# A change to a kernel

A Trainium2 kernel in Tile for eight cores. Each change is traced through the code before it is run; then its result is given, and at the end why.

## The inputs

From the reference program:

~~~python
D_MODEL = 1024
BATCH = 1
SEQ = 1024
DEPTH = 1
CHUNK = 64
MEM_LEN = 256
CONV_DIM = D_MODEL
CONV_WIDTH = 3
SB_HEADS = 16
SB_HEAD_DIM = 64
SB_DIM = SB_HEADS * SB_HEAD_DIM
SB_BLOCK = 128
X_HEADS = 4
X_HEAD_DIM = 256
X_DIM = X_HEADS * X_HEAD_DIM
N_BRANCH = 3
D_FF = 4 * D_MODEL
EPS = 1e-6
IN_SPLITS = [CONV_DIM, CONV_DIM, CONV_DIM, SB_DIM, SB_DIM, SB_DIM, X_DIM, N_BRANCH * D_MODEL]
IN_COLS = int(sum(IN_SPLITS))
kernel_name = "hybrid_conv_stickbreaking_memxattn_block"
_drawn_inputs = setup_float32
def setup_float32(seed: int = 0) -> dict:
    key = jax.random.key(0)
    ks = jax.random.split(key, 20)
    f32 = jnp.float32
    def nrm(k, shape, fan_in):
        return jax.random.normal(k, shape, f32) * (fan_in ** -0.5)
    def gain(k, shape):
        return 1.0 + 0.02 * jax.random.normal(k, shape, f32)
    L = DEPTH
    return {
        "x": jax.random.normal(ks[0], (BATCH, SEQ, D_MODEL), f32),
        "mem": jax.random.normal(ks[1], (BATCH, MEM_LEN, D_MODEL), f32),
        "g_mix": gain(ks[2], (L, D_MODEL)),
        "g_mem": gain(ks[3], (L, D_MODEL)),
        "w_in": nrm(ks[4], (L, D_MODEL, IN_COLS), D_MODEL),
        "conv_w": nrm(ks[5], (L, CONV_WIDTH, CONV_DIM), CONV_WIDTH),
        "w_conv_out": nrm(ks[6], (L, CONV_DIM, D_MODEL), CONV_DIM),
        "w_sb_out": nrm(ks[7], (L, SB_DIM, D_MODEL), SB_DIM),
        "q_norm_g": gain(ks[8], (L, X_HEAD_DIM)),
        "k_norm_g": gain(ks[9], (L, X_HEAD_DIM)),
        "w_mem_kv": nrm(ks[10], (L, D_MODEL, 2 * X_DIM), D_MODEL),
        "w_x_out": nrm(ks[11], (L, X_DIM, D_MODEL), X_DIM),
        "w_out": nrm(ks[12], (L, D_MODEL, D_MODEL), D_MODEL),
        "g_mlp": gain(ks[13], (L, D_MODEL)),
        "w_up": nrm(ks[14], (L, D_MODEL, D_FF), D_MODEL),
        "w_down": nrm(ks[15], (L, D_FF, D_MODEL), D_FF),
    }
def setup_float32(seed=0):
    import zlib
    import numpy as np
    out = dict(_drawn_inputs(seed))
    spreads = {}
    factors = {'g_mix': 2.896, 'g_mem': 8.0, 'q_norm_g': 8.0, 'k_norm_g': 8.0, 'g_mlp': 12.154}
    for name, (base, spread) in spreads.items():
        noise = np.random.default_rng([zlib.crc32(name.encode()), seed]).standard_normal(out[name].shape)
        drawn = base * np.exp(spread * noise) if base else spread * noise
        out[name] = __import__('jax').numpy.asarray(drawn.astype(out[name].dtype))
    for name, factor in factors.items():
        out[name] = (out[name] * factor).astype(out[name].dtype)
    return out
def setup_inputs():
    return {k: jnp.asarray(v).astype(jnp.bfloat16) for k, v in setup_float32(0).items()}
~~~

## The kernel

This version passes the check below.

~~~python
import concourse.bass as bass
import concourse.tile as tile
from concourse import mybir
from concourse.masks import make_identity
BF = mybir.dt.bfloat16
F16 = mybir.dt.float16
F32 = mybir.dt.float32
ACT = mybir.ActivationFunctionType
ALU = mybir.AluOpType
AX = mybir.AxisListType
GROUPS = [list(range(8))]
EPS = 1e-6
ZMAX = 44.0
NBIG = 15
NBIG2 = 3
FILL = [(1, 1), (1, 1), (1, 1), (1, 1), (1, 1), (1, 1)] + [(2, 1)] * 8
def input_shard_spec():
    eight = ("core_a", "core_b", "hbm")
    return {
        "w_mem_kv": (None, None, eight),
        "conv_w": (None, None, eight),
        "x": (None, eight, None),
    }
def kernel(tc, ins, outs):
    nc = tc.nc
    ENG = mybir.EngineType
    with tc.manual_schedule(engines={ENG.PE, ENG.Activation, ENG.DVE, ENG.Pool, ENG.SP}):
        _kernel(tc, nc, ins, outs)
def _kernel(tc, nc, ins, outs):
    x = ins["x"][0]
    mem = ins["mem"][0]
    w_in = ins["w_in"][0]
    out = outs[0][0]
    chain = []
    def after(d, first):
        tc.add_manual_dep(
            d.ins, first.ins.name,
            mybir.DependencyInfo(mybir.DependencyClass.Sync, mybir.DependencyReason.DATA),
            reason="pace the loads",
        )
    pace = [3]
    def load(depth=0, **dma):
        d = nc.sync.dma_start(**dma)
        depth = depth or pace[0]
        if len(chain) >= depth:
            after(d, chain[-depth])
        chain.append(d)
    with (
        tc.tile_pool(name="const", bufs=1) as const,
        tc.tile_pool(name="keep", bufs=1) as keep,
        tc.tile_pool(name="wbig", bufs=NBIG) as wbig,
    ):
        psum_cm = tc.tile_pool(name="psum", bufs=1, space=bass.MemoryType.PSUM)
        psum = psum_cm.__enter__()
        def ps(name, shape=(128, 512), dt=F32, tag="ps", bufs=3):
            return psum.tile(list(shape), dt, tag=tag, name=name, bufs=bufs)
        def slot(name, pool=wbig):
            return pool.tile([128, 4096], BF, tag="w", name=name)
        def whalf(t, src, h):
            src = src.rearrange("(k p) n -> p k n", p=128)
            v = t[:].rearrange("p (k n) -> p k n", k=4)
            for q in range(2):
                load(out=v[:, 2 * q : 2 * q + 2, :], in_=src[:, 4 * h + 2 * q : 4 * h + 2 * q + 2, :])
            return v
        def wdown(t, i, h):
            src = ins["w_down"][0][:, 256 * i : 256 * i + 256].rearrange("(k p) n -> p k n", p=128)
            v = t[:].rearrange("p (k n) -> p k n", k=16)
            for q in range(2):
                load(out=v[:, 8 * q : 8 * q + 8, :], in_=src[:, 16 * h + 8 * q : 16 * h + 8 * q + 8, :])
            return v
        kvall = slot("kvall")[:].rearrange("p (r f) -> p r f", r=8)
        wt = {}
        wt["w_x_out"] = [slot(f"w_x_out{h}") for h in range(2)]
        hT = [slot(f"hT{h}")[:].rearrange("p (r k t) -> p r k t", r=8, k=4) for h in range(2)]
        for nm in ("w_conv_out", "w_sb_out", "w_out"):
            wt[nm] = [slot(f"{nm}{h}") for h in range(2)]
        pa_cm = tc.tile_pool(name="pha", bufs=1)
        pa = pa_cm.__enter__()
        p0_cm = tc.tile_pool(name="p0", bufs=1)
        p0 = p0_cm.__enter__()
        warm = p0.tile([128, 512], BF, name="warm")
        nc.vector.memset(warm[:], 0.0)
        pwarm = ps("pwarm")
        def spin(n, cols=512):
            for _ in range(n):
                nc.tensor.matmul(pwarm[:, 0:cols], warm[:, 0:128], warm[:, 0:cols], start=True, stop=True)
        memt = [p0.tile([128, 1024], BF, name=f"memt{i}") for i in range(2)]
        nc.scalar.dma_start(out=memt[0][:], in_=mem[0:128, :])
        nc.scalar.preload_act_table_set("natural_log_exp_and_others")
        xown = p0.tile([128, 1024], BF, name="xown")
        load(out=xown[:], in_=x)
        vga = const.tile([16, 128], BF, name="vga")
        for i, nm in enumerate(("g_mix", "g_mem")):
            nc.sync.dma_start(out=vga[8 * i : 8 * i + 8, :], in_=ins[nm].rearrange("o (k p) -> (o k) p", p=128))
        load(out=memt[1][:], in_=mem[128:256, :])
        wkv = p0.tile([128, 8, 256], BF, name="wkv")
        load(out=wkv[:], in_=ins["w_mem_kv"][0].rearrange("(k p) n -> p k n", p=128))
        sp_id = nc.sync.partition_id()
        wg = {}
        def load_win(name, group, parts=1):
            t = pa.tile([128, 8, 128], BF, tag="win", name="w_" + name, bufs=7)
            n = 8 // parts
            for i in range(parts):
                load(
                    out=t[:, n * i : n * i + n],
                    in_=w_in[128 * n * i : 128 * n * i + 128 * n, bass.ds(sp_id * 128 + group * 1024, 128)].rearrange(
                        "(k p) n -> p k n", p=128
                    ),
                )
            wg[name] = t
        load_win("q", 3)
        load_win("k", 4, 2)
        k_loads = chain[-2:]
        load_win("v", 5)
        ident = const.tile([128, 128], BF, name="ident")
        make_identity(nc, ident[:])
        vec = const.tile([15, 128], BF, name="vec")
        epsc = const.tile([128, 1], F32, name="epsc")
        nc.vector.memset(epsc[:], EPS)
        onesb = const.tile([128, 1], BF, name="onesb")
        nc.vector.memset(onesb[:], 1.0)
        tri = const.tile([128, 128], F16, name="tri")
        ones = const.tile([128, 128], F16, name="ones")
        msk = const.tile([128, 128], F32, name="msk")
        nc.vector.memset(ones[:], -1.0)
        nc.vector.memset(msk[:], ZMAX)
        gmix = const.tile([128, 16], F32, name="gmix")
        vcol = const.tile([128, 15], F32, name="vcol")
        gqk = const.tile([128, 2], F32, name="gqk")
        def rstd_of(pool, ss, n, width, name):
            r = pool.tile([128, width], F32, tag="rstd", name=name, bufs=4)
            nc.scalar.activation(out=r[:], in_=ss, func=ACT.Ln, scale=1.0 / n, bias=epsc[:])
            nc.scalar.activation(out=r[:], in_=r[:], func=ACT.Exp, scale=-0.5)
            return r
        ox = keep.tile([128, 8, 128], BF, name="ox")
        xoT = keep.tile([128, 8, 128], BF, name="xoT")
        mg = keep.tile([128, 8, 128], F32, name="mg")
        names = ("h0", "h1", "kv", "q", "g2", "u", "g0", "g1", "s")
        recv = {n: keep.tile([128, 8, 128], BF, name="recv_" + n)[:] for n in names[3:]}
        recv["kv"] = kvall
        for h in range(2):
            recv[f"h{h}"] = hT[h].rearrange("p r k t -> p r (k t)")
        qT = pa.tile([128, 1024], BF, name="qT")
        kT = pa.tile([128, 1024], BF, name="kT")
        vt = pa.tile([128, 8, 128], BF, name="vt")
        pay = pa.tile([128, 512], BF, name="pay")
        cc_cm = tc.collective(
            replica_groups=GROUPS, shared_outs=[recv[n] for n in names], sems=len(names) + 1, stream="a"
        )
        cc = cc_cm.__enter__()
        nc.gpsimd.dma_start(out=vec[8:10, :], in_=ins["q_norm_g"].rearrange("o (k p) -> (o k) p", p=128))
        nc.gpsimd.dma_start(out=vec[10:12, :], in_=ins["k_norm_g"].rearrange("o (k p) -> (o k) p", p=128))
        nc.gpsimd.dma_start(out=vec[0:8, :], in_=ins["g_mlp"].rearrange("o (k p) -> (o k) p", p=128))
        nc.gpsimd.dma_start(out=vec[12:15, :], in_=ins["conv_w"][0])
        def exchange(n, src, **how):
            sem = cc.sems[names.index(n)]
            local = cc.sems[-1] if n in ("h0", "h1") else None
            inc = cc.remote_dma_broadcast_einops(recv[n], src, remote_sem=sem, local_sem=local, **how)
            cc.wait_inc(sem, inc, acquire=[recv[n]])
        def a2a(n, src):
            exchange(n, src[:], rearrange="R P S F -> S P R F")
        spin(12, 256)
        pga = ps("pga", (128, 16), BF)
        nc.tensor.transpose(pga[:], vga[:], ident[0:16, 0:16])
        def stats(src, ss):
            junk = p0.tile([128, 1024], BF, tag="junk", name="junk", bufs=1)
            nc.scalar.activation(out=junk[:], in_=src[:], func=ACT.Square, accum_out=ss)
        def transp(src, dst, g, ks=range(8), tag="z"):
            pt = ps("pt", (128, 8, 128), BF, tag=tag, bufs=2 if tag == "z" else 3)
            for i, k in enumerate(ks):
                nc.tensor.transpose(pt[:, i, :], src[:, k * 128 : k * 128 + 128], ident[:])
            n = len(ks)
            if g is None:
                nc.scalar.activation(out=dst, in_=pt[:, 0:n, :], func=ACT.Copy)
            else:
                return nc.vector.tensor_tensor(
                    out=dst, in0=pt[:, 0:n, :], in1=g.unsqueeze(2).to_broadcast([128, n, 128]), op=ALU.mult
                )
        memT = p0.tile([128, 8, 256], BF, name="memT")
        mss = p0.tile([128, 2], F32, name="mss")
        oss = p0.tile([128, 2], F32, name="oss")
        orst = p0.tile([128, 1], F32, name="orst")
        ajunk = p0.tile([128, 1024], BF, name="ajunk")
        cut = 640
        nc.scalar.activation(out=ajunk[:, 0:cut], in_=xown[:, 0:cut], func=ACT.Square, accum_out=oss[:, 0:1])
        nc.vector.scalar_tensor_tensor(
            out=ajunk[:, cut:1024], in0=xown[:, cut:1024], scalar=1.0, in1=xown[:, cut:1024],
            op0=ALU.mult, op1=ALU.mult, accum_out=oss[:, 1:2],
        )
        nc.vector.tensor_scalar(
            out=oss[:, 1:2], in0=oss[:, 1:2], scalar1=1.0 / 1024, scalar2=EPS, op0=ALU.mult, op1=ALU.add
        )
        nc.vector.tensor_copy(out=gmix[:], in_=pga[:])
        nc.scalar.activation(out=orst[:], in_=oss[:, 0:1], func=ACT.Ln, scale=1.0 / 1024, bias=oss[:, 1:2])
        nc.scalar.activation(out=orst[:], in_=orst[:], func=ACT.Exp, scale=-0.5)
        hn = [p0.tile([128, 512], BF, name=f"hn{h}") for h in range(2)]
        hown = p0.tile([128, 8, 128], BF, name="hown")
        spin(16, 64)
        for h in range(2):
            nc.vector.tensor_scalar(
                out=hn[h][:], in0=xown[:, 512 * h : 512 * h + 512], scalar1=orst[:], scalar2=None, op0=ALU.mult
            )
        for h in range(2):
            pt = ps("pt", (128, 4, 128), BF, tag="z", bufs=2)
            for k in range(4):
                nc.tensor.transpose(pt[:, k, :], hn[h][:, k * 128 : k * 128 + 128], ident[:])
            if h == 0:
                t = nc.vector.tensor_tensor(
                    out=hown[:, 0:4, :], in0=pt[:], in1=gmix[:, 0:4].unsqueeze(2).to_broadcast([128, 4, 128]),
                    op=ALU.mult,
                )
                after(k_loads[0], t)
                for i in range(2):
                    stats(memt[i], mss[:, i : i + 1])
            else:
                for k in range(4):
                    nc.scalar.activation(
                        out=hown[:, 4 + k, :], in_=pt[:, k, :], func=ACT.Copy, scale=gmix[:, 4 + k : 5 + k]
                    )
            exchange(
                f"h{h}", hown[:, 4 * h : 4 * h + 4, :].rearrange("p k t -> p (k t)"), repeat="R P F -> S P R F"
            )
        nc.gpsimd.affine_select(
            out=tri[:], in_=ones[:], compare_op=ALU.is_ge, fill=0.0, base=0,
            pattern=[[-1, 128]], channel_multiplier=1,
        )
        nc.gpsimd.affine_select(
            out=msk[:], in_=msk[:], compare_op=ALU.is_gt, fill=-30000.0, base=0,
            pattern=[[1, 128]], channel_multiplier=-1,
        )
        load_win("xq", 6)
        for nm, g in (("ch", 0), ("cb", 1), ("cc", 2), ("g2", 9), ("g0", 7)):
            load_win(nm, g)
        W = {}
        W["w_x_out"] = [whalf(wt["w_x_out"][h], ins["w_x_out"][0], h) for h in range(2)]
        load_win("g1", 8)
        for nm in ("w_conv_out", "w_sb_out", "w_out"):
            W[nm] = [whalf(wt[nm][h], ins[nm][0], h) for h in range(2)]
        def wup_half(i, h, pool=wbig):
            return whalf(slot(f"wup{i}_{h}", pool), ins["w_up"][0][:, i * 1024 : i * 1024 + 1024], h)
        pace[0] = 2
        wup = [[wup_half(i, h) for h in range(2)] for i in range(4)]
        wdn = [[wdown(slot("wdn0_0"), 0, 0)], [], [], []]
        for i in range(2):
            t = transp(memt[i], memT[:, :, i * 128 : i * 128 + 128], gmix[:, 8:16], tag="z" if i else "ps")
        after(k_loads[1], t)
        rm = rstd_of(p0, mss[:], 1024, 2, "rm")
        pk = ps("pk", (128, 2, 256))
        buf = p0.tile([128, 2, 512], BF, name="buf")
        kvf = p0.tile([128, 2, 256], F32, name="kvf")
        kss = p0.tile([128, 2], F32, name="kss")
        kj = p0.tile([128, 256], BF, name="kj")
        for i in range(2):
            for k in range(8):
                nc.tensor.matmul(
                    pk[:, i, :], memT[:, k, i * 128 : i * 128 + 128], wkv[:, k, :], start=(k == 0), stop=(k == 7)
                )
            if i == 0:
                transp(xown, xoT[:], None)
        pv = ps("pv", (128, 15), BF)
        nc.tensor.transpose(pv[:, 0:15], vec[:], ident[0:15, 0:15])
        nc.vector.tensor_copy(out=vcol[:], in_=pv[:, 0:15])
        nc.vector.scalar_tensor_tensor(
            out=gqk[:], in0=vcol[:, 8:10], scalar=1.0 / 16.0, in1=vcol[:, 10:12], op0=ALU.mult, op1=ALU.mult
        )
        for i in range(2):
            nc.vector.tensor_scalar(
                out=kvf[:, i, :], in0=pk[:, i, :], scalar1=rm[:, i : i + 1], scalar2=None, op0=ALU.mult
            )
            nc.scalar.activation(out=kj[:], in_=kvf[:, i, :], func=ACT.Square, accum_out=kss[:, i : i + 1])
        nc.gpsimd.tensor_copy(out=buf[:, 1, :], in_=kvf[:].rearrange("p a b -> p (a b)"))
        rk = rstd_of(p0, kss[:], 256, 2, "rk")
        kn = p0.tile([128, 2, 256], BF, name="kn")
        for i in range(2):
            nc.vector.tensor_scalar(
                out=kn[:, i, :], in0=kvf[:, i, :], scalar1=rk[:, i : i + 1], scalar2=None, op0=ALU.mult
            )
        dv_id = nc.vector.partition_id()
        def kv_tail():
            pkt = ps("pkt", (128, 2, 256), BF)
            for i in range(2):
                for d in range(2):
                    nc.tensor.transpose(pkt[:, d, i * 128 : i * 128 + 128], kn[:, i, d * 128 : d * 128 + 128], ident[:])
            for d in range(2):
                nc.vector.tensor_scalar(
                    out=buf[:, 0, d * 256 : d * 256 + 256], in0=pkt[:, d, :], scalar1=gqk[:, d : d + 1],
                    scalar2=None, op0=ALU.mult,
                )
            nc.vector.tensor_copy(
                out=pay[:], in_=buf[:].rearrange("p a b -> p (a b)")[:, bass.ds((dv_id // 4) * 512, 512)]
            )
            cc.wait_inc(
                cc.sems[-1], 2 * nc.gpsimd.remote_dma_broadcast_local_sem_inc, acquire_for_writing=[hown[:]],
                block_collective=True,
            )
            exchange("kv", pay[:], repeat="R P F -> S P R F")
        def proj(name, j, done, p=None):
            p = ps("p_" + name)[:] if p is None else p
            def part(a):
                for k in range(4):
                    nc.tensor.matmul(
                        p.rearrange("p (r t) -> p r t", r=4), wg[name][:, 4 * a + k, :],
                        hT[a][:, 4 * j : 4 * j + 4, k, :], start=(a + k == 0), stop=(a + k == 4),
                    )
            part(0)
            yield
            part(1)
            done(p)
            yield
        pq = ps("p_q", (128, 2, 512), tag="z", bufs=2)
        def q_proj(j):
            def q_done(p):
                if j == 1:
                    nc.scalar.activation(out=qT[:, 0:512], in_=pq[:, 0, :], func=ACT.Copy, scale=0.125)
                    nc.vector.tensor_scalar(
                        out=qT[:, 512:1024], in0=pq[:, 1, :], scalar1=0.125, scalar2=None, op0=ALU.mult
                    )
            yield from proj("q", j, q_done, pq[:, j, :])
        def k_proj(j):
            def k_done(p):
                nc.vector.tensor_copy(out=kT[:, j * 512 : j * 512 + 512], in_=p[:])
            yield from proj("k", j, k_done)
        def v_proj(j):
            move = (lambda o, i: nc.scalar.activation(out=o, in_=i, func=ACT.Copy)) if j == 0 else (
                lambda o, i: nc.vector.tensor_copy(out=o, in_=i))
            p = ps("p_v", (128, 4, 128))
            for i in range(4):
                tt = 4 * j + i
                for k in range(8):
                    nc.tensor.matmul(
                        p[:, i, :], hT[k // 4][:, tt, k % 4, :], wg["v"][:, k, :], start=(k == 0), stop=(k == 7)
                    )
                if i % 2:
                    if i == 3:
                        move(vt[:, 4 * j : 4 * j + 4, :], p[:])
                    yield
        def run(g, n=10**6):
            for _ in range(n):
                if next(g, 0) == 0:
                    return
        Q = [q_proj(j) for j in range(2)]
        K = [k_proj(j) for j in range(2)]
        for g in Q + K:
            run(g, 1)
        for g in Q:
            run(g)
        kv_tail()
        for g in K:
            run(g)
        run(v_proj(0))
        p0_cm.__exit__(None, None, None)
        p1_cm = tc.tile_pool(name="p1", bufs=1, reuse_waits="tile")
        p1 = p1_cm.__enter__()
        def snd(name):
            return p1.tile([128, 8, 128], BF, tag="snd", name=name, bufs=4)
        def half(t, j):
            return t[:, 4 * j : 4 * j + 4, :].rearrange("p a b -> p (a b)")
        soon = []
        def later(*steps):
            soon.append(list(steps))
        def tick():
            for steps in list(soon):
                steps.pop(0)()
                if not steps:
                    soon.remove(steps)
        def xq_work():
            qxT = snd("qxT")
            for j in range(2):
                def done(p, j=j):
                    nc.vector.tensor_copy(out=half(qxT, j), in_=p[:])
                yield from proj("xq", j, done)
            a2a("q", qxT)
        def conv_work():
            cp = p1.tile([128, 1026], BF, name="cp")
            nc.gpsimd.memset(cp[:, 0:2], 0.0)
            uT = snd("uT")
            for j in range(2):
                lo = j * 512
                ch = p1.tile([128, 512], F32, tag="cv", name="ch", bufs=3)
                acc = p1.tile([128, 512], F32, tag="cv", name="acc", bufs=3)
                def h_done(p):
                    nc.vector.tensor_copy(out=ch[:], in_=p[:])
                def b_done(p):
                    nc.vector.tensor_copy(out=half(uT, j), in_=p[:])
                def c_done(p):
                    own = cp[:, lo + 2 : lo + 514]
                    nc.vector.tensor_tensor(out=own, in0=p[:], in1=ch[:], op=ALU.mult)
                    nc.gpsimd.tensor_scalar(
                        out=acc[:], in0=own, scalar1=vcol[:, 14:15], scalar2=None, op0=ALU.mult
                    )
                def taps(j=j, lo=lo, acc=acc):
                    for w in (1, 0):
                        nc.vector.scalar_tensor_tensor(
                            out=acc[:], in0=cp[:, lo + w : lo + w + 512], scalar=vcol[:, 12 + w : 13 + w], in1=acc[:],
                            op0=ALU.mult, op1=ALU.add,
                        )
                    nc.vector.tensor_tensor(out=half(uT, j), in0=half(uT, j), in1=acc[:], op=ALU.mult)
                yield from proj("ch", j, h_done)
                yield from proj("cb", j, b_done)
                yield from proj("cc", j, c_done)
                later(lambda: None, taps, *([lambda: a2a("u", uT)] if j else []))
        def cross_work():
            qx = recv["q"]
            qsq = p1.tile([128, 8, 128], BF, tag="a", name="qsq", bufs=3)
            nc.gpsimd.tensor_tensor(out=qsq[:], in0=qx, in1=qx, op=ALU.mult)
            yield
            yield
            pss = ps("pss", (128, 4))
            for h in range(4):
                for d in range(2):
                    nc.tensor.matmul(pss[:, h : h + 1], qsq[:, 2 * h + d, :], onesb[:], start=(d == 0), stop=(d == 1))
            rq = rstd_of(p1, pss[:], 256, 4, "rq")
            mx = p1.tile([128, 4], F32, name="mx")
            den = p1.tile([128, 4], F32, name="den")
            nm = p1.tile([128, 4], F32, name="nm")
            pr = p1.tile([128, 4, 256], BF, name="pr")
            for hh in range(2):
                h2s = slice(2 * hh, 2 * hh + 2)
                p = ps("psc", (128, 2, 256))
                for i in range(2):
                    h = 2 * hh + i
                    for d in range(2):
                        nc.tensor.matmul(
                            p[:, i, :], qx[:, 2 * h + d, :], kvall[:, h, d * 256 : d * 256 + 256],
                            start=(d == 0), stop=(d == 1),
                        )
                nc.vector.tensor_reduce(out=mx[:, h2s], in_=p[:], axis=AX.X, op=ALU.max)
                nc.vector.scalar_tensor_tensor(
                    out=nm[:, h2s], in0=mx[:, h2s], scalar=-1.0, in1=rq[:, h2s], op0=ALU.mult, op1=ALU.mult
                )
                yield
                for i in range(2):
                    h = 2 * hh + i
                    nc.scalar.activation(
                        out=pr[:, h, :], in_=p[:, i, :], func=ACT.Exp, bias=nm[:, h : h + 1], scale=rq[:, h : h + 1],
                        accum_out=den[:, h : h + 1],
                    )
                yield
                yield
            rden = p1.tile([128, 4], F32, name="rden")
            nc.vector.reciprocal(out=rden[:], in_=den[:])
            for h in range(4):
                nc.gpsimd.tensor_scalar(
                    out=pr[:, h, :], in0=pr[:, h, :], scalar1=rden[:, h : h + 1], scalar2=None, op0=ALU.mult
                )
            yield
            yield
            yield
            ppt = ps("ppt", (128, 8, 128), BF)
            for h in range(4):
                for m in range(2):
                    nc.tensor.transpose(ppt[:, 2 * h + m, :], pr[:, h, m * 128 : m * 128 + 128], ident[:])
            prT = p1.tile([128, 8, 128], BF, name="prT")
            nc.vector.tensor_copy(out=prT[:], in_=ppt[:])
            yield
            yield
            for hf in range(2):
                p = ps("pox", (128, 4, 128))
                for c in range(4):
                    h, d = 2 * hf + c // 2, c % 2
                    for m in range(2):
                        nc.tensor.matmul(
                            p[:, c, :], kvall[:, 4 + h, m * 256 + d * 128 : m * 256 + d * 128 + 128],
                            prT[:, 2 * h + m, :], start=(m == 0), stop=(m == 1),
                        )
                nc.vector.tensor_copy(out=ox[:, 4 * hf : 4 * hf + 4, :], in_=p[:])
                yield
        def gate_work(n):
            gT = snd("gT" + n)
            for j in range(2):
                def done(p, j=j):
                    t = p1.tile([128, 512], F32, tag="cv", name="gf", bufs=3)
                    nc.vector.tensor_scalar(out=t[:], in0=p[:], scalar1=-ZMAX, scalar2=None, op0=ALU.max)
                    steps = [
                        lambda: nc.scalar.activation(out=t[:], in_=t[:], func=ACT.Exp, scale=-1.0),
                        lambda: nc.scalar.activation(out=t[:], in_=t[:], func=ACT.Ln, bias=1.0),
                        lambda: nc.scalar.activation(out=half(gT, j), in_=t[:], func=ACT.Exp, scale=-1.0),
                    ]
                    later(*steps, *([lambda: a2a(n, gT)] if j else []))
                yield from proj(n, j, done)
        def mm_T(w, rhs, tile, hf, ks, cs=range(4)):
            for c in cs:
                col = (4 * hf + c) * 128
                for k in ks:
                    nc.tensor.matmul(
                        tile[:, c, :], w[k // 4][:, k % 4, col : col + 128], rhs[:, k, :],
                        start=(k == 0 and c == 0), stop=(k == 7), skip_group_check=True,
                    )
        def branch(i, bank, pool):
            w, rhs, g = (("w_x_out", ox, "g2"), ("w_conv_out", recv["u"], "g0"), ("w_sb_out", recv["s"], "g1"))[i]
            for hf in range(2):
                p = bank("py")
                for c in (0, 2):
                    mm_T(W[w], rhs, p, hf, range(8), range(c, c + 2))
                    if c == 0:
                        yield
                hs = slice(4 * hf, 4 * hf + 4)
                if i == 0:
                    nc.vector.tensor_tensor(out=mg[:, hs, :], in0=p[:], in1=recv[g][:, hs, :], op=ALU.mult)
                else:
                    t = pool.tile([128, 4, 128], F32, tag="cv", name="mt", bufs=3)
                    nc.vector.tensor_tensor(out=t[:], in0=p[:], in1=recv[g][:, hs, :], op=ALU.mult)
                    nc.vector.tensor_tensor(
                        out=(mg if i == 1 else mgb)[:, hs, :], in0=t[:], in1=mg[:, hs, :], op=ALU.add
                    )
                yield
        def ps_bank(name):
            return ps(name, (128, 4, 128))
        oT = snd("oT")
        units = [(0, b) for b in (3, 2, 1, 0)] + [(1, b) for b in range(7, -1, -1)]
        st = {}
        acc_s = {0: None, 1: None}
        po = {}
        def s1(n):
            j, b = units[n]
            c0 = max(0, 128 * b - 512 * j)
            z = ps("z", (128, 2, 512), tag="z", bufs=2)
            for h in range(2):
                nc.tensor.matmul(
                    z[:, h, c0:512], kT[64 * h : 64 * h + 64, b * 128 : b * 128 + 128],
                    qT[64 * h : 64 * h + 64, j * 512 + c0 : j * 512 + 512],
                    start=True, stop=False, skip_group_check=True,
                )
            cc0 = c0
            if 128 * b >= 512 * j:
                zd = z[:, :, c0 : c0 + 128]
                nc.vector.tensor_tensor(
                    out=zd, in0=zd, in1=msk[:].unsqueeze(1).to_broadcast([128, 2, 128]), op=ALU.min
                )
                cc0 = c0 + 128
            if cc0 < 512:
                zr = z[:, :, cc0:512]
                nc.vector.tensor_scalar(out=zr, in0=zr, scalar1=ZMAX, scalar2=None, op0=ALU.min)
            e = p1.tile([128, 2, 512], F32, tag="e", name="e", bufs=1)
            nc.scalar.activation(out=e[:, :, c0:512], in_=z[:, :, c0:512], func=ACT.Exp)
            st[n] = (z, e, c0)
        def s1b(n):
            z, e, c0 = st[n]
            s = p1.tile([128, 2, 512], F16, tag="s", name="s", bufs=3)
            nc.scalar.activation(out=s[:, :, c0:512], in_=e[:, :, c0:512], func=ACT.Ln, bias=1.0)
            st[n] = (z, s, c0)
        def s2(n):
            j, b = units[n]
            z, s, c0 = st[n]
            prev = acc_s[j]
            for h in range(2):
                nc.tensor.matmul(
                    z[:, h, c0:512], tri[:], s[:, h, c0:512], start=False, stop=prev is None, skip_group_check=True
                )
            if prev is not None:
                old, o0 = prev
                for h in range(2):
                    nc.tensor.matmul(
                        z[:, h, o0:512], ones[:], old[:, h, o0:512], start=False, stop=True, skip_group_check=True
                    )
            if b > 0:
                if prev is None:
                    acc_s[j] = (s, c0)
                else:
                    new = p1.tile([128, 2, 512], F16, tag="sps", name="sps", bufs=2)
                    nc.vector.tensor_tensor(
                        out=new[:, :, o0:512], in0=old[:, :, o0:512], in1=s[:, :, o0:512], op=ALU.add
                    )
                    if c0 < o0:
                        nc.vector.tensor_copy(out=new[:, :, c0:o0], in_=s[:, :, c0:o0])
                    acc_s[j] = (new, c0)
            a = p1.tile([128, 2, 512], BF, tag="a", name="a", bufs=3)
            nc.scalar.activation(out=a[:, :, c0:512], in_=z[:, :, c0:512], func=ACT.Exp)
            st[n] = (a, c0)
        def s3(n):
            j, b = units[n]
            a, c0 = st.pop(n)
            first = j not in po
            if first:
                po[j] = ps("po", tag="o", bufs=1)
            for h in range(2):
                nc.tensor.matmul(
                    po[j][64 * h : 64 * h + 64, c0:512], vt[:, b, 64 * h : 64 * h + 64], a[:, h, c0:512],
                    start=first, stop=b == 0, skip_group_check=True,
                )
            if b == 0:
                nc.scalar.activation(out=half(oT, j), in_=po[j][:], func=ACT.Copy)
        def fillers():
            yield from v_proj(1)
            yield from xq_work()
            C = conv_work()
            X = cross_work()
            for i in range(6):
                if i == 3:
                    next(X)
                next(C)
                yield
            def rest():
                yield from C
                yield from gate_work("g2")
                yield from gate_work("g0")
                yield from gate_work("g1")
            R = rest()
            while next(X, 0) is None:
                next(R, 0)
                yield
            yield from branch(0, ps_bank, p1)
            yield from R
        def ticking(g):
            for _ in g:
                tick()
                yield
        F = ticking(fillers())
        N = len(units)
        for n in range(N + 2):
            if n < N:
                s1(n)
            run(F, FILL[n][0])
            if 1 <= n <= N:
                s2(n - 1)
            if n < N:
                s1b(n)
            run(F, FILL[n][1])
            if n >= 2:
                s3(n - 2)
        a2a("s", oT)
        run(F)
        run(ticking(branch(1, ps_bank, p1)))
        cc_cm.__exit__(None, None, None)
        p1_cm.__exit__(None, None, None)
        pa_cm.__exit__(None, None, None)
        psum_cm.__exit__(None, None, None)
        psum_cm = tc.tile_pool(name="psumb", bufs=1, space=bass.MemoryType.PSUM, reuse_waits="tile")
        psum = psum_cm.__enter__()
        with (
            tc.tile_pool(name="phb", bufs=1, reuse_waits="tile") as pb,
            tc.tile_pool(name="wbig2", bufs=NBIG2, reuse_waits="tile") as wbig2,
        ):
            pace[0] = 3
            order = [(0, 1), (1, 0), (1, 1), (2, 0), (2, 1), (3, 0), (3, 1)]
            for n, (i, h) in enumerate(order):
                wdn[i].append(wdown(slot(f"wdn{i}_{h}", wbig2 if n < NBIG2 else wbig), i, h))
            def bank(name):
                return ps(name, (128, 4, 128), tag="b", bufs=6)
            mgb = pb.tile([128, 8, 128], BF, name="mgb")
            run(branch(2, bank, pb))
            x2 = pb.tile([128, 8, 128], BF, name="x2")
            h2 = pb.tile([128, 8, 128], BF, name="h2")
            xsq = pb.tile([128, 8, 128], BF, name="xsq")
            xg = pb.tile([128, 8, 128], BF, name="xg")
            nc.vector.tensor_tensor(
                out=xg[:], in0=xoT[:], in1=vcol[:, 0:8].unsqueeze(2).to_broadcast([128, 8, 128]), op=ALU.mult
            )
            late = []
            def x2_done(p, hf):
                for c in range(4):
                    k = 4 * hf + c
                    nc.vector.scalar_tensor_tensor(
                        out=h2[:, k, :], in0=p[:, c, :], scalar=vcol[:, k : k + 1], in1=xg[:, k, :],
                        op0=ALU.mult, op1=ALU.add,
                    )
                late.append((p, hf))
            px = [bank("px0"), bank("px1")]
            for hf in range(2):
                mm_T(W["w_out"], mgb, px[hf], hf, range(4))
            for hf in range(2):
                mm_T(W["w_out"], mgb, px[hf], hf, range(4, 8))
                x2_done(px[hf], hf)
            for p, hf in late:
                hs = slice(4 * hf, 4 * hf + 4)
                nc.vector.tensor_tensor(out=x2[:, hs, :], in0=p[:], in1=xoT[:, hs, :], op=ALU.add)
            nc.gpsimd.tensor_tensor(out=xsq[:], in0=x2[:], in1=x2[:], op=ALU.mult)
            aT = pb.tile([128, 32, 128], BF, name="aT")
            def up_done(i):
                def done(p, hf):
                    r = pb.tile([128, 4, 128], F32, tag="relu", name="relu", bufs=2)
                    nc.scalar.activation(out=r[:], in_=p[:], func=ACT.Relu)
                    nc.vector.tensor_tensor(
                        out=aT[:, 8 * i + 4 * hf : 8 * i + 4 * hf + 4, :], in0=r[:], in1=p[:], op=ALU.mult
                    )
                return done
            pu = [bank("pu0"), bank("pu1")]
            for hf in range(2):
                mm_T(wup[0], h2, pu[hf], hf, range(4))
            for hf in range(2):
                mm_T(wup[0], h2, pu[hf], hf, range(4, 8))
                up_done(0)(pu[hf], hf)
            for i in range(1, 4):
                for hf in range(2):
                    p = bank("pu")
                    mm_T(wup[i], h2, p, hf, range(8))
                    up_done(i)(p, hf)
            pms = ps("pms", (128, 1), tag="t", bufs=2)
            for k in range(8):
                nc.tensor.matmul(pms[:], xsq[:, k, :], onesb[:], start=(k == 0), stop=(k == 7))
            r2 = pb.tile([128, 1], F32, name="r2")
            nc.vector.tensor_scalar(out=r2[:], in0=pms[:], scalar1=1.0 / 1024, scalar2=EPS, op0=ALU.mult, op1=ALU.add)
            m2 = pb.tile([128, 1], F32, name="m2")
            nc.vector.tensor_copy(out=m2[:], in_=r2[:])
            nc.vector.reciprocal(out=r2[:], in_=r2[:])
            x2t = pb.tile([128, 1024], BF, name="x2t")
            pxt = ps("px2t", (128, 8, 128), BF, tag="t", bufs=2)
            for k in range(8):
                nc.tensor.transpose(pxt[:, k, :], x2[:, k, :], ident[:])
            nc.vector.tensor_copy(out=x2t[:], in_=pxt[:].rearrange("p a b -> p (a b)"))
            x2s = pb.tile([128, 256], BF, name="x2s")
            nc.vector.tensor_scalar(out=x2s[:], in0=x2t[:, 768:1024], scalar1=m2[:], scalar2=None, op0=ALU.mult)
            ev = [slot(f"every{c}") for c in range(2)]
            every = [t[:].rearrange("p (c r f) -> p c r f", c=2, r=8) for t in ev]
            with tc.collective(replica_groups=GROUPS, shared_outs=[t[:] for t in ev], sems=10, stream="b") as oc:
                out_r = out.rearrange("(r p) f -> p r f", p=128)
                def send(c, g, mine, ts, part):
                    dst = every[g // 2][ts, g % 2, :, part]
                    inc = oc.remote_dma_broadcast_einops(
                        dst, mine, remote_sem=oc.sems[c], local_sem=oc.sems[9], repeat="R P F -> S P R F"
                    )
                    oc.wait_inc(oc.sems[c], inc, acquire=[dst])
                def store(eng, g, ts):
                    eng.dma_start(out=out_r[ts, :, 256 * g : 256 * g + 256], in_=every[g // 2][ts, g % 2])
                for c in range(2):
                    cs = slice(128 * c, 128 * c + 128)
                    p = ps("pdn", (128, 128), tag="b", bufs=6)
                    for k in range(32):
                        nc.tensor.matmul(
                            p[:], aT[:, k, :], wdn[0][k // 16][:, k % 16, cs], start=(k == 0), stop=(k == 31)
                        )
                    mine = pb.tile([128, 128], BF, tag=f"mine{c}", name="mine", bufs=1)
                    nc.vector.scalar_tensor_tensor(
                        out=mine[:], in0=p[:], scalar=r2[:], in1=x2t[:, cs], op0=ALU.mult, op1=ALU.add
                    )
                    send(c, 0, mine[:], slice(0, 128), cs)
                ready = 0, slice(0, 128)
                pieces = [(128 * (c % 2) // 2, 256 * (c // 2), 128) for c in range(2, 7)] + [(64, 768, 64), (64, 896, 64)]
                for c, (t0, c0, n) in enumerate(pieces, 2):
                    g, ts, part = c0 // 256, slice(t0, t0 + 64), slice(c0 % 256, c0 % 256 + 2 * n)
                    scaled = {6: 0, 8: 1}.get(c)
                    p = [ps("pdn", (128, n), tag="b", bufs=6)[64 * i : 64 * i + 64, :] for i in range(2)]
                    for k in range(32):
                        for i in range(2):
                            w0 = part.start + n * i
                            nc.tensor.matmul(
                                p[i], aT[:, k, ts], wdn[g][k // 16][:, k % 16, w0 : w0 + n],
                                start=(k == 0), stop=(k == 31 and i != scaled), skip_group_check=True,
                            )
                            if k == 31 and i == scaled:
                                nc.tensor.matmul(
                                    p[i], ident[:, ts], x2s[:, w0 : w0 + n],
                                    start=False, stop=True, skip_group_check=True,
                                )
                    mine = pb.tile([128, 2 * n], BF, tag=f"mine{c}", name="mine", bufs=1)
                    for i in range(2):
                        cs = slice(n * i, n * i + n)
                        if i == scaled:
                            nc.scalar.activation(out=mine[ts, cs], in_=p[i], func=ACT.Copy, scale=r2[ts])
                        else:
                            nc.vector.scalar_tensor_tensor(
                                out=mine[ts, cs], in0=p[i], scalar=r2[ts], in1=x2t[ts, c0 + n * i : c0 + n * i + n],
                                op0=ALU.mult, op1=ALU.add,
                            )
                    send(c, g, mine[ts], ts, part)
                    if ready != (g, ts):
                        store(nc.scalar if c < 7 else nc.sync, *ready)
                    ready = g, ts
                store(nc.sync, *ready)
                oc.wait_inc(
                    oc.sems[9], 9 * nc.gpsimd.remote_dma_broadcast_local_sem_inc, block_collective=True,
                )
        psum_cm.__exit__(None, None, None)
~~~

## The check

Each version is built for the chip and then run in the instruction-level simulator with its race detector on. The run must end, and the outputs must be finite and agree with the reference within bounds. A version can fail by a data race, a semaphore race, a deadlock, NaN or inf, wrong values, a read of memory that it has not written, or a refusal by the build. The simulator fills memory that was never written with NaN and refuses most reads of bytes that still belong to an earlier tile. Tile gives a tile its slot at its first write; tiles of one tag take their slots in the order in which the code first writes them, while other ready work may be reordered; a deadlock over slots is found when the kernel is built.

## Change 1, to the kernel above

~~~diff
--- before.py
+++ after.py
@@ -356,6 +356,7 @@
         def half(t, j):
             return t[:, 4 * j : 4 * j + 4, :].rearrange("p a b -> p (a b)")
         soon = []
+        gates = []
         def later(*steps):
             soon.append(list(steps))
         def tick():
@@ -363,6 +364,8 @@
                 steps.pop(0)()
                 if not steps:
                     soon.remove(steps)
+            if gates:
+                gates.pop(0)()
         def xq_work():
             qxT = snd("qxT")
             for j in range(2):
@@ -476,7 +479,9 @@
                         lambda: nc.scalar.activation(out=t[:], in_=t[:], func=ACT.Ln, bias=1.0),
                         lambda: nc.scalar.activation(out=half(gT, j), in_=t[:], func=ACT.Exp, scale=-1.0),
                     ]
-                    later(*steps, *([lambda: a2a(n, gT)] if j else []))
+                    gates.extend(steps)
+                    if j:
+                        gates.append(lambda: a2a(n, gT))
                 yield from proj(n, j, done)
         def mm_T(w, rhs, tile, hf, ks, cs=range(4)):
             for c in cs:
~~~

### Trace

1. The diff, hunk by hunk.
   - Hunk 1 adds a list `gates` beside `soon`.
   - Hunk 2 makes `tick()` pop and call one entry of `gates` after serving `soon`.
   - Hunk 3 puts the three ScalarE steps of each gate half, and for j=1 the send `a2a(n, gT)`, into `gates` instead of `later`. Touched: tag "cv" (3 slots), tag "snd" (4 slots), recv g2/g0/g1 and their semaphores. No shape changes.

2. Rate of the queue. Before, each pending list gave up one step per tick, so halves overlapped. Now one step in all leaves per tick. A gate takes four ticks (`proj` yields twice per half) and puts in 3 + 4 = 7 steps. The backlog can therefore grow, and the ticks have to be counted.

3. Ticks, one per yield of `fillers()`.
   - `v_proj(1)`: 1-2. `xq_work`: 3-6. Six trips of C: 7-12.
   - X has one yield consumed at i=3. It then has 1 + 6 + 3 + 2 + 2 = 14 more, so the `while` loop covers 13-26.
   - In that loop R runs the last six yields of C (13-18), g2 (19-22) and g0 (23-26).
   - `branch(0)`: 27-30. `yield from R` runs g1: 31-34.
   - FILL offers 6·2 + 8·3 = 36 calls, so F ends inside the main loop and the later `run(F)` adds nothing.

4. Contents of `gates`. `done` runs just before the second yield of each half: ticks 20, 22 (g2), 24, 26 (g0), 32, 34 (g1).
   - Ticks 20-22: the three steps of g2 j0. 23-25: those of g2 j1. 26: `a2a("g2")`, leaving 7.
   - 27-29: g0 j0. 30-32: g0 j1 (at 32 three g1 steps join). 33: `a2a("g0")`.
   - 34: four more join, and the Exp of g1 j0 is popped. Six remain: Ln and Exp of j0; Exp, Ln, Exp of j1; `a2a("g1")`.

5. Do the earlier readers still follow their sends? `branch(0)` starts after tick 26 and reads recv["g2"] in step 28, behind the `a2a("g2")` of tick 26 and its `cc.wait_inc(sem, inc, acquire=[recv[n]])`. `branch(1)` reads recv["g0"] from step 36, after the send of tick 33. Both close.

6. Do delayed readers of `t` block tag "cv"? First writes in order: ch0, acc0, ch1, acc1, then gf at 20, 22, 24, 26, 32, 34, then `mt` at 36 and 38. The gf of 26 takes the slot of the gf of 20, last used at 22. That of 32 replaces the one of 22, done at 25; that of 34 replaces the one of 24, done at 29. `mt` at 36 replaces the one of 26, done at 32; `mt` at 38 replaces the one of 32, whose last step is at 36. Each release is written before the reuse, so no slot cycle appears.

7. Do the lambdas bind the right names? `t` is local to each `done`, `j=j` is a default, and `n`, `gT` belong to one `gate_work`. The `steps` list keeps each half's own closures. That closes.

8. Is the remainder drained? The only ticks after 34 come from `run(ticking(branch(1, ps_bank, p1)))`. `branch` yields twice per half, giving ticks 35-38. They pop Ln and Exp of g1 j0, then Exp and Ln of g1 j1. The final Exp into `half(gT, 1)` and `a2a("g1", gT)` stay in the list. The next line is `cc_cm.__exit__`, and the later `run(branch(2, bank, pb))` is not wrapped in `ticking`. No printed line calls them afterwards.
   Against the old code: at tick 34 the j1 list lost its first step, and 35-37 ran the other three, the send included. So four ticks were enough then.

9. Consequence. recv["g1"] is a `keep` tile whose only writer is the g1 exchange. It is listed in `shared_outs`, which hands over a destination; no printed line fills it. `branch(2)` executes `in1=recv[g][:, hs, :]` with g = "g1" on VectorE. Those bytes are never written on any core. No wait on the g1 semaphore is emitted either, so nothing hangs on it. Unwritten memory holds NaN, which would carry through `mgb` to the output, but the read itself comes first. Whether the builder rejects the unwritten tile earlier is not shown.

10. Weighing. Slots, bindings, g2 and g0 hold. The dropped send of g1 is certain on every schedule, two steps short of a drained queue. The forecast is a read of never-written memory at the first gate multiply of `branch(2)`; NaN is the next likeliest label for the same fault.

Verdict before the run: it reads memory that it has not written, or goes out of bounds (chance of passing: 2 in 100).

### Result

The version read memory that it had not written, or went out of bounds.

~~~text
concourse.bass_interp.WorkerFailure: Worker process crashed during simulation: 1 (exit code 1), 2 (exit code 1), 3 (exit code 1), 5 (exit code 1), 7 (exit code 1), 8 (exit code 1)
Worker 1 raised RuntimeError: Attempt to read data for sbuf tensor recv_g1_174 (id: 43) accessed memory that's uninitialized
(The other workers' errors are in this exception's `raised`, and on stderr.)
~~~

## Trying a fix

Steps 8 and 9 found this fault: Worker 1's uninitialized sbuf tensor recv_g1_174 (id: 43) is the `recv["g1"]` whose send stays in `gates`. A repair can call every remaining entry, in order, before `cc_cm.__exit__` and while p1 is open; draining after `branch(1)` keeps the queue's pacing.

~~~diff
--- before.py
+++ after.py
@@ -627,4 +627,6 @@
         run(F)
         run(ticking(branch(1, ps_bank, p1)))
+        while gates:
+            gates.pop(0)()
         cc_cm.__exit__(None, None, None)
         p1_cm.__exit__(None, None, None)
~~~

The loop calls the two entries left after tick 38, the last Exp into `half(gT, 1)` and then `a2a("g1", gT)`, so `branch(2)` waits for the declared count. The last gf tile keeps its slot, since `mt` at 38 replaces the gf of 32, finished at 36. The new risk is a fault in late slot use or in the delayed g1 send that the missing write hid; g1 was already sent after "s" before the change, so this weighs little. Chance of passing: 92 in 100.

The patched version passed the check.

The run confirms that draining `gates` there brings back the last Exp and the g1 send, and with slots, order and waits as they then stand nothing else fails in the check; the patched version was not run on a chip. It cures the fault. It gives up the one-entry-per-tick spacing for those two entries, which come after all of `branch(1)`. No other printed list is left undrained.

## Why change 1 failed

The rule comes from the code: a queued lambda that nothing calls emits no instruction, and a wait that is never declared holds nothing back. `exchange` is the only writer of `recv["g1"]` and also makes its `cc.wait_inc`, so the write and the wait were lost together. Before the change each list in `soon` gave up one step per tick, which put the g1 send at tick 37, inside `branch(1)`.

The fault is not the simulator's alone: the kernel never writes these bytes, so `branch(2)` would multiply by whatever SBUF held there.

The trace in hindsight. The forecast was right. Step 8 decided it. Recounting gives the same: 2 + 4 + 6 + 14 + 4 + 4 = 34 ticks, 36 FILL calls, seven entries left after tick 26, six after 34, two after 38. The slot order in step 6 also recounts, and the pass of the patched version, which leaves those ticks as they were, agrees with it. Step 9 left open whether the builder would reject the tile earlier; the result settles that, since the program reached simulation and the read was refused there. Its remark that `shared_outs` fills nothing rested on unprinted code, and the message agrees with it.

To carry over. When a change alters how deferred steps are queued or served, count the entries against every remaining tick and any explicit drain, and check that each send is called before the code that reads its destination.
